# Two-layer block network with recurrent mixers, cross-attention and MLPs in split fp32

A Trainium2 kernel in Tile, and a series of changes to it. Each change is traced through the code, then its result is given.

The kernel runs two layers, each a recurrent mixer (`rglru`, then `rwkv`), a cross-attention and an MLP, with `tail` adding the residual and preparing the next input. A dry run of `network` records every weight request in `plan`; the build then lets `take` load entries ahead and split them into F32R high and low parts as far as `depth`, `ahead` and `ROOM` allow. Most matmuls are three products of such parts accumulated in PSUM, and the MLP uses seven half-size products per block in place of eight. Nearly all working tiles share the 45 slots of tag `u`, while the two large `z` tiles serve as operands and later as the accumulator `acc`. Tile orders engines and DMAs by the recorded reads and writes of each tile, and gives slots of a tag in the order of the first writes in the code.

## The kernel

This version passes the check below. Parts that the changes do not touch are left out, as marked.

~~~python
from contextlib import ExitStack
import concourse.bass as bass
import concourse.tile as tile
from concourse import mybir
from concourse.masks import make_identity
F32 = mybir.dt.float32
F32R = mybir.dt.float32r
AF = mybir.ActivationFunctionType
ALU = mybir.AluOpType
AX = mybir.AxisListType
PSUM = bass.MemoryType.PSUM
DRAM = bass.MemoryType.DRAM
BUFS = {"u": 45}
LATE = 2
FETCH = (0, 2)
HALVES = 6
START = (1, 2, 2)
UP = (2, 2)
DOWN = (2, 2)
DSUMS = {"t1": ((0, 0), (0, 1), (0, 0)), "t2": ((0, 0), (1, 1), (0, 0)),
         "t3": ((0, 1), (1, 1), (0, 1)), "t4": ((1, 0), (1, 0), (0, 0))}
ROOM = {"w": 2}
D = 1024
KT = 8
EPS = 1e-6
class Nothing:
    def __getattr__(self, name):
        return self
    def __getitem__(self, key):
        return self
    def __call__(self, *a, **k):
        return self
    def __iter__(self):
        return iter([self, self])
class Net:
    def __init__(self, ctx, tc, I, plan=None):
        self.rec = plan is None
        self.plan = [] if self.rec else plan
        self.taken = self.loaded = self.split_done = 0
        self.raws, self.parts, self.rows = {}, {}, {}
# ... lines 41 to 49 left out
        self.cpool = ctx.enter_context(tc.tile_pool(name="cp", bufs=1))
        self.up = ctx.enter_context(tc.tile_pool(name="up", bufs=1))
        self.zp = ctx.enter_context(tc.tile_pool(name="zp", bufs=1))
        self.sp = ctx.enter_context(tc.tile_pool(name="sp", bufs=24))
        self.pstack = None
        self.psum_layout(4, 0)
        self.dp = ctx.enter_context(tc.tile_pool(name="dp", bufs=1, space=DRAM))
        nc = self.nc
        self.ident = self.const([128, 128], "ident")
        if not self.rec:
            make_identity(nc, self.ident)
        self.nhalf = self.const([128, 16], "nhalf")
        nc.gpsimd.memset(self.nhalf, -0.5)
        self.mem = [self.unit() for _ in range(2)]
        for i, t in enumerate(self.mem):
            nc.sync.dma_start(t, I["mem"][0, i * 128:i * 128 + 128, :])
        self.cols()
        self.cols_fill(nc.scalar, 128)
    def pin(self, ins):
        return self.tc.keep_in_program_order(ins)
    def nm(self, s):
        self.n += 1
        return f"{s}{self.n}"
    def const(self, shape, name):
        return self.cpool.tile(shape, F32, name=name, tag=name)
    def unit(self, dt=F32, tag="u"):
        return self.up.tile([128, 1024], dt, name=self.nm(tag), tag=tag, bufs=BUFS[tag])
    def half_big(self, shape, dt=F32):
        return self.zp.tile([128] + shape, dt, name=self.nm("z"), tag="z", bufs=2)
    def big(self, shape=(8, 512)):
        return [self.half_big(list(shape)) for _ in range(2)]
    def small(self, n=4):
        return self.sp.tile([128, 4], F32, name=self.nm("s"), tag="s")[:, :n]
    def psum_layout(self, two, one):
        if self.rec:
            self.pp = self.pq = Nothing()
            return
        if self.pstack is not None:
            self.pstack.close()
        self.pstack = self.ctx.enter_context(ExitStack())
        pool = lambda n, b: self.pstack.enter_context(self.tc.tile_pool(name=self.nm(n), bufs=b, space=PSUM))
        self.pp = pool("pp", two) if two else None
        self.pq = pool("pq", one) if one else None
    def psum(self):
        return self.pp.tile([128, 1024], F32, name=self.nm("p"), tag="p")
    def bank(self):
        return self.pq.tile([128, 512], F32, name=self.nm("q"), tag="q")
    def dram(self, shape, dt=F32):
        n = self.nm("d")
        return self.dp.tile(shape, dt, name=n, tag=n)
# ... lines 100 to 105 left out
        def add(name, ap, n):
            nonlocal pos
            rows.append((ap.rearrange("a (k p) -> (a k) p", p=128), pos, n * 8))
            self.coli[name] = pos
            pos += n * 8
# ... lines 111 to 126 left out
    def cols_fill(self, queue, upto):
        nc = self.nc
        t = self.unit()
        start = self.col_rows[0][1]
        o = 0
        while self.col_rows and self.col_rows[0][1] + self.col_rows[0][2] <= upto:
            ap, pos, n = self.col_rows.pop(0)
            queue.dma_start(t[o:o + n, 0:128], ap)
            o += n
        p = self.part()
        nc.tensor.transpose(p[:, :o], t[:o, 0:128], self.ident[:o, :o])
        nc.vector.tensor_copy(self.colt[:, start:start + o], p[:, :o])
    def col(self, name, k):
        i = self.coli[name] + k
        return self.colt[:, i:i + 1]
    def colv(self, name, n=8):
        i = self.coli[name]
        return self.colt[:, i:i + n]
    def bcast(self, row):
        t = self.unit()
        self.nc.sync.dma_start(t, row.partition_broadcast(128))
        return t
    def split(self, src, h=None, l=None, view=None, eng=None):
        h = self.unit(F32R) if h is None else h
        l = self.unit(F32R) if l is None else l
# ... lines 152 to 193 left out
    def take(self, desc):
        if self.rec:
            self.plan.append(desc)
            return Nothing() if desc[0] in "dab" else (Nothing(), Nothing())
        i = self.taken
        assert self.plan[i][0] == desc[0], (self.plan[i], desc)
        self.taken += 1
        while self.within(i, self.loaded, self.depth + self.ahead):
            self.raws[self.loaded] = self.load(self.plan[self.loaded])
            self.loaded += 1
            self.advance(i)
        self.advance(i)
        return self.parts.pop(i)
    def within(self, i, j, room):
        return j < len(self.plan) and sum(ROOM.get(e[0], 1) for e in self.plan[i + 1:j + 1]) <= room
    def advance(self, i):
        while self.split_done < self.loaded and self.within(i, self.split_done, self.depth):
            j = self.split_done
            raw = self.raws.pop(j)
            kind = self.plan[j][0]
            if kind == "w":
# ... lines 215 to 219 left out
            elif kind == "b":
                self.parts[j] = self.combine_d(*self.plan[j][1:])
            else:
                self.parts[j] = self.split(raw)
            self.split_done += 1
    def part(self):
        return self.bank() if self.pq is not None else self.psum()[:, 0:512]
    def halves(self):
        if self.pq is not None:
            return [self.bank() for _ in range(2)]
        p = self.psum()
        return [p[:, 0:512], p[:, 512:1024]]
    def wf(self, w, f):
        return self.take(("f", w[:, f * 128:f * 128 + 128]))
    def wk(self, rows):
        return self.take(("k", rows if isinstance(rows, list) else [rows]))
    def mm3(self, o, a, b, first, last, **kw):
        ah, al = a
        bh, bl = b
        mm = self.nc.tensor.matmul
        mm(o, ah, bh, start=first, stop=False, **kw)
        mm(o, ah, bl, start=False, stop=False, **kw)
        mm(o, al, bh, start=False, stop=last, **kw)
    def rstd(self, src, junk, n=D, eps=EPS, ss=None):
        nc = self.nc
        if ss is None:
            ss = self.small(1)
            nc.scalar.activation(junk, src, AF.Square, accum_out=ss)
# ... lines 248 to 252 left out
    def prenorm_tile(self, x):
        o = self.unit()
        r = self.rstd(x, o)
        self.nc.vector.tensor_scalar(o, x, r, None, ALU.mult)
        return o
    def half(self, n=512, tiles=None):
        m = 1024 // n
        c = KT // m
        tiles = [self.unit(F32R) for _ in range(2 * c)] if tiles is None else tiles
        h, l = tiles[:c], tiles[c:]
        at = lambda t, k: t[k // m][:, (k % m) * n:(k % m) * n + n]
        return [(at(h, k), at(l, k)) for k in range(KT)]
    def transpose_in(self, xs, g, raw=None, dst=None):
        nc = self.nc
        n = 128 * len(xs)
        dst = self.half(n) if dst is None else dst
        for k in range(KT):
            if k % 2 == 0:
                p = self.halves()
            o = p[k % 2][:, :n]
            for i, x in enumerate(xs):
                nc.tensor.transpose(o[:, i * 128:i * 128 + 128], x[:, k * 128:k * 128 + 128], self.ident)
            gc = self.colt[:, g + k:g + k + 1]
            h, l = dst[k]
            nc.scalar.activation(h, o, AF.Copy, scale=gc)
            if raw is not None:
                nc.scalar.activation(raw(k), o, AF.Copy, scale=gc)
                nc.gpsimd.tensor_tensor(l, raw(k), h, ALU.subtract)
            else:
                nc.vector.scalar_tensor_tensor(l, o, gc, h, ALU.mult, ALU.subtract)
        return dst
    def combine_in(self, xs, hf, g, B):
        nc = self.nc
        raw = B.setdefault("raw", {})
        for k in range(KT):
            if k % 2 == 0:
                t = raw[hf, k // 2] = self.unit()
                pair = self.halves()
            o = slice((k % 2) * 512, (k % 2) * 512 + 512)
            p = pair[k % 2]
            for i, x in enumerate(xs):
                nc.tensor.transpose(p[:, i * 128:i * 128 + 128], x[:, k * 128:k * 128 + 128], self.ident)
            nc.scalar.activation(t[:, o], p, AF.Copy, scale=self.colt[:, g + k:g + k + 1])
        def parts(name, ts, big=False):
            if big:
                z = self.half_big([4, 1024], F32R)
                st = [z[:, i, :] for i in range(4)]
            else:
                st = [self.unit(F32R) for _ in range(4)]
            for i, t in enumerate(ts):
                self.split(t, st[i], st[2 + i])
            at = lambda o, k: st[o + k // 2][:, (k % 2) * 512:(k % 2) * 512 + 512]
            B[name] = [(at(0, k), at(2, k)) for k in range(4)]
        r = lambda h, j: [raw[h, 2 * j + i] for i in range(2)]
        if hf == 0:
            parts("b11", r(0, 0), True)
            parts("b21", r(0, 1), True)
            return
        b11, b21, b12, b22 = r(0, 0), r(0, 1), r(1, 0), r(1, 1)
# ... lines 312 to 343 left out
    def combine_d(self, name, g):
        f = self.rows[g]
        if name in DSUMS:
            o, x, y = DSUMS[name]
            for i in range(2):
                self.nc.gpsimd.tensor_tensor(f[o][i], f[x][i], f[y][i], ALU.subtract)
            return [self.split(f[o][0]), self.split(f[o][1], eng=self.nc.gpsimd)]
        return [self.split(t) for t in f[{"b11": (0, 0), "b21": (1, 0), "b22": (1, 1)}[name]]]
    def product(self, o, a, b, first, last):
        h, l = a
        for k in range(4):
            ks = slice(k * 128, k * 128 + 128)
            self.mm3(o, (h[:, ks], l[:, ks]), b[k], first and k == 0, last and k == 3, skip_group_check=True)
    def cphase(self, w, n, B, func, evac, ahead=2):
        nc = self.nc
        a, b = slice(0, 512), slice(512, 1024)
        st = {}
        def begin(i):
            two, first = self.take(("w", w, i))
            h, l = first
            x, z = self.part(), self.part()
            c0, c1 = self.unit(), self.unit()
            self.product(x, (h[:, a], l[:, a]), B["b11"], True, False)
            nc.scalar.copy(c0[:, a], x)
            self.product(z, (h[:, b], l[:, b]), B["b21"], True, True)
            nc.vector.tensor_add(c0[:, a], c0[:, a], z)
            st[i] = x, c0, c1, two, first
        def finish(i):
            x, c0, c1, two, first = st[i]
            st[i] = x, [], c0, c1, self.combine_w(two, first)
        def p6(x, y, c0, c1, A):
            self.product(x, A["s2"], B["t2"], False, False)
            nc.scalar.copy(c0[:, b], x)
        def p5(x, y, c0, c1, A):
            y.append(self.part())
            self.product(y[0], A["s1"], B["t1"], True, False)
            nc.scalar.copy(c1[:, b], y[0])
        def p7(x, y, c0, c1, A):
            self.product(x, A["s3"], B["t3"], False, False)
            nc.vector.tensor_add(c1[:, b], c1[:, b], x)
        def p3(x, y, c0, c1, A):
            self.product(y[0], A["s4"], B["b22"], False, True)
            nc.vector.tensor_add(c0[:, b], c0[:, b], y[0])
        def p4(x, y, c0, c1, A):
            self.product(x, A["a22"], B["t4"], False, True)
            nc.scalar.activation(c1[:, a], x, func)
        def end(i):
            c0, c1 = st.pop(i)[2:4]
            nc.scalar.activation(c0, c0, func)
            nc.scalar.activation(c1[:, b], c1[:, b], func)
            behind.append(evac(i, c0, c1))
        behind = []
        def rest():
            while behind:
                behind.pop(0)()
        def together(two, mid=lambda: None):
            for i in two:
                if i == n - 1:
                    self.depth, self.ahead = 0, 0
                begin(i)
                finish(i)
            mid()
            for step in (p5, p6, p7, p3, p4):
                for i in two:
                    step(*st[i])
            for i in two:
                end(i)
        together(range(ahead), self.catch_up)
        for i in range(ahead, n - 2):
            begin(i)
            finish(i)
            rest()
            for step in (p6, p5, p7, p3, p4):
                step(*st[i])
            end(i)
        together(range(n - 2, n), rest)
# ... lines 420 to 437 left out
    def tile_of(self, z):
        return lambda tt: z[tt // 4][:, :, (tt % 4) * 128:(tt % 4) * 128 + 128]
    def tphase(self, rows, z, post):
        zs = {}
        def zsplit(tt):
            if tt < 8:
                zs[tt] = self.split(z(tt), view=lambda t: t.rearrange("p (k t) -> p k t", t=128))
# ... lines 445 to 458 left out
    def catch_up(self):
        while self.later:
            self.later.pop(0)()
    def tail(self, grow, xsrc, xdst, nextg, raw=None, last=False, combine=False):
        nc = self.nc
        gb = self.bcast(grow)
        st = {"xs": []}
        xt = {} if combine else []
        mlp = last or raw is not None
        def turn(xs, hf):
            if combine:
                return self.combine_in(xs, hf, nextg, xt)
            xt.append(self.transpose_in(xs, nextg, None if raw is None else (lambda k: raw[hf][:, k, :])))
        todo, held = {}, {}
        def fetch(tt):
            if tt < 8 and tt not in held:
                held[tt] = self.unit()
                nc.sync.dma_start(held[tt], xsrc[tt * 128:tt * 128 + 128, :])
        def first(tt, src, ss):
            o = self.unit()
            r = self.rstd(src, o, ss=ss)
            for n in range(1 + FETCH[last]):
                fetch(tt + n)
            x = held[tt]
            def second():
                if last and tt >= HALVES:
                    for n in range(2):
                        s = slice(n * 512, n * 512 + 512)
                        y = self.unit()
                        nc.vector.scalar_tensor_tensor(y[:, s], src[:, s], r, gb[:, s], ALU.mult, ALU.mult)
                        nc.vector.tensor_add(y[:, s], y[:, s], x[:, s])
                        (nc.sync, nc.scalar)[n].dma_start(xdst[tt * 128:tt * 128 + 128, s], y[:, s])
                    return
                nc.vector.scalar_tensor_tensor(o, src, r, gb, ALU.mult, ALU.mult)
                nc.vector.tensor_add(x, o, x)
                nc.sync.dma_start(xdst[tt * 128:tt * 128 + 128, :], x)
                if last:
                    return
                rn = self.rstd(x, o)
                def third():
                    nc.vector.tensor_scalar(o, x, rn, None, ALU.mult)
                    st["xs"].append(o)
                    if tt % 4 == 3:
                        self.later.append(lambda xs=st["xs"]: turn(xs, tt // 4))
                        st["xs"] = []
                todo[tt, 2] = third
            todo[tt, 1] = second
        def post(tt, src, ss=None):
            self.catch_up()
            first(tt, src, ss)
            for t, n in ((tt - 1, 1), (tt - 2, 2)) + (((tt, 1), (tt - 1, 2), (tt, 2)) if tt == 7 or mlp and tt == 3 else ()):
                if (t, n) in todo:
                    todo.pop((t, n))()
        return post, xt
# ... lines 513 to 522 left out
    def lncol(self, layer, i):
        return self.coli["ln"] + (layer * 6 + i) * 8
    def rglru_cols(self):
# ... lines 526 to 538 left out
        nc.vector.tensor_scalar(self.gbh, self.colv("gate_b", 16), 0.5, None, ALU.mult)
    def rglru(self, xt, post):
        nc, I = self.nc, self.I
        self.rglru_cols()
# ... lines 543 to 591 left out
        def y_tiles(fs):
            def evac(f, p):
                y = self.unit()
                nc.scalar.activation(y, p, AF.Gelu_apprx_tanh, bias=self.col("b_in", f))
                ys[f] = y
            self.fphase(w_in, fs, xt, evac)
        def mix(f):
            y, h = ys.pop(f), hs.pop(f)
            for hf in range(2):
                s = slice(hf * 512, hf * 512 + 512)
                nc.vector.tensor_mul(z[hf][:, f, :], y[:, s], h[:, s])
# ... lines 603 to 611 left out
        def post_b(tt, p):
            t = self.unit()
            nc.vector.tensor_add(t, p, bb)
            post(tt, t)
# ... lines 616 to 628 left out
    def memory_out(self):
        for i, t in enumerate(self.mt_tiles):
            self.pin(self.nc.sync.dma_start(self.mtd[i], t.bitcast(F32)))
    def memory_again(self):
        tiles = [self.unit(F32R) for _ in range(4)]
        for i, t in enumerate(tiles):
            self.nc.gpsimd.dma_start(t, self.mtd[i])
        self.mt = self.half(256, tiles)
# ... lines 637 to 662 left out
    def kv_flush(self):
        if self.kv_store is not None:
            d, t = self.kv_store
            self.pin(self.nc.sync.dma_start(d, t[:, 0:512]))
            self.kv_store = None
    def kv_load(self, layer):
# ... lines 669 to 680 left out
        return kt, vt
    def xattn(self, layer, xt, post):
        nc, I = self.nc, self.I
        q = {}
        def evac(f, p):
            q[f] = self.split(p)
# ... lines 687 to 717 left out
        def flip(e):
# ... lines 719 to 723 left out
            return self.split(p)
        def values(hd, hf, pt):
            ph, pl = pt
            p = self.psum()
            for j in range(2):
                c = slice(hd * 256 + j * 128, hd * 256 + j * 128 + 128)
                for mt in range(2):
                    s = slice(mt * 512, mt * 512 + 512)
                    vh, vl = vt[mt]
                    self.mm3(p[:, j * 512:j * 512 + 512], (vh[:, c], vl[:, c]), (ph[:, s], pl[:, s]), mt == 0, mt == 1)
            nc.scalar.copy(z[hf][:, 2 * hd:2 * hd + 2, :], p.rearrange("p (j t) -> p j t", t=512))
# ... lines 735 to 745 left out
    def mlp(self, layer, xt, raw, post, late=None):
# ... lines 747 to 750 left out
        def out(i, c0, c1):
# ... lines 752 to 764 left out
                nc.gpsimd.dma_start(to[:, 3:5], half(st[0]))
                tt(s3, r11, r21, ALU.subtract)
                tt(s4, r12, s2, ALU.subtract)
                nc.gpsimd.dma_start(to[:, 5:7], half(st[1]))
            return sums
        self.depth, self.ahead = UP
        self.psum_layout(0, 8)
        rest = self.cphase(up, 16, xt, AF.Relu, out)
        self.depth, self.ahead = DOWN
        acc = self.big((4, 1024))
        raw += [t.rearrange("p t (k c) -> p (t k) c", c=512) for t in acc]
        left, right = slice(0, 512), slice(512, 1024)
        steps = (("p1", 0, "b11", "x", True, False, ((0, left, True),)),
                 ("p2", 1, "b21", "z", True, True, ((0, left, False),)),
                 ("p5", 3, "t1", "y", True, False, ((1, right, True),)),
                 ("p6", 4, "t2", "x", False, False, ((0, right, True),)),
                 ("p3", 6, "b22", "y", False, True, ((0, right, False),)),
                 ("p7", 5, "t3", "x", False, False, ((1, right, False),)),
                 ("p4", 2, "t4", "x", False, True, ((1, left, True),)))
        W = lambda g: self.take(("d", down[g * 1024:g * 1024 + 1024, :], g))
        W(0)
        for g in range(4):
            if late is not None and g == LATE:
                late()
            ps = {}
            for n, (name, qa, qb, bank, begins, ends, to) in enumerate(steps):
                if n == 5 and g < 3:
                    W(g + 1)
                A = self.take(("a", g, qa))
                B = self.take(("b", qb, g))
                for p in range(4):
                    if begins:
                        ps[bank, p] = self.bank()
                    o = ps[bank, p]
                    for j in range(4):
                        at = slice((j % 2) * 512 + p * 128, (j % 2) * 512 + p * 128 + 128)
                        bt = slice((j % 2) * 512, (j % 2) * 512 + 512)
                        self.mm3(o, [t[:, at] for t in A[j // 2]], [t[:, bt] for t in B[j // 2]],
                                 begins and j == 0, ends and j == 3, skip_group_check=True)
                    for e, s, new in to:
                        to_ = acc[e][:, p, s]
                        if new and g == 0:
                            nc.scalar.copy(to_, o)
                        else:
                            nc.vector.tensor_add(to_, to_, o)
                    if g == 3 and name == "p3":
                        post(p, acc[0][:, p, :])
                    if g == 3 and name == "p7" and layer == 1 and p == 3:
                        sq = [self.small(1) for _ in range(2)]
                        nc.scalar.activation(self.unit()[:, right], acc[1][:, 3, right], AF.Square, accum_out=sq[0])
                    if g == 3 and name == "p4":
                        if layer == 1 and p == 3:
                            nc.scalar.activation(self.unit()[:, left], acc[1][:, 3, left], AF.Square, accum_out=sq[1])
                            nc.gpsimd.tensor_tensor(sq[0], sq[0], sq[1], ALU.add)
                            post(7, acc[1][:, 3, :], sq[0])
                        else:
                            post(4 + p, acc[1][:, p, :])
                if g == 0 and n == 1:
                    rest()
SO, ST, ML, ME = (2, 5, 7, 10), (6, 7, 8, 11), (10, 9, 11, 14), (12, 10, 13, 16)
DA = (2, 1)
LD = 6
POST = lambda nc: nc.vector
LC = 0.5 * 0.6065306597126334
def rwkv_consts(self):
    nc = self.nc
    c = self.const
    self.omu = c([128, 48], "omu")
    nc.vector.tensor_scalar(self.omu, self.colv("mu", 48), -1.0, 1.0, ALU.mult, ALU.add)
    self.w0h = c([128, 8], "w0h")
    nc.vector.tensor_scalar(self.w0h, self.colv("w0"), 0.5, None, ALU.mult)
    self.a0h = c([128, 8], "a0h")
    nc.vector.tensor_scalar(self.a0h, self.colv("a0"), 0.5, None, ALU.mult)
    self.kah = c([128, 8], "kah")
    nc.vector.tensor_scalar(self.kah, self.colv("k_a"), 0.5, None, ALU.mult)
    self.kam = c([128, 8], "kam")
    nc.vector.tensor_scalar(self.kam, self.colv("k_a"), -1.0, 1.0, ALU.mult, ALU.add)
    self.ind = c([128, 2], "ind")
    nc.gpsimd.memset(self.ind, 0.0)
    nc.gpsimd.memset(self.ind[0:64, 0:1], 1.0)
    nc.gpsimd.memset(self.ind[64:128, 1:2], 1.0)
    self.id64 = c([128, 64], "id64")
    nc.vector.tensor_add(self.id64, self.ident[:, 0:64], self.ident[:, 64:128])
    self.mask1 = c([128, 128], "mask1")
    nc.gpsimd.memset(self.mask1, 1.0)
    self.mask2 = c([128, 64], "mask2")
    nc.gpsimd.memset(self.mask2, 1.0)
    for h in range(2):
        r = slice(h * 64, h * 64 + 64)
        nc.gpsimd.affine_select(self.mask1[r, 0:64], self.mask1[r, 0:64], pattern=[[1, 64]], base=0,
                                channel_multiplier=-1, compare_op=ALU.is_ge, fill=0.0)
        nc.gpsimd.affine_select(self.mask2[r, :], self.mask2[r, :], pattern=[[1, 64]], base=-1,
                                channel_multiplier=-1, compare_op=ALU.is_ge, fill=0.0)
    self.db = c([128, 256], "db")
    self.pc = c([128, 128], "pc")
    self.ones = c([128, 128], "ones")
    nc.gpsimd.memset(self.ones, 0.0)
    for h in range(2):
        nc.gpsimd.memset(self.ones[h * 64:h * 64 + 64, h * 64:h * 64 + 64], 1.0)
def rwkv_make_mix(self, X, i, hf):
# ... lines 865 to 877 left out
    return out
def rwkv_lora_weights(self, parts):
    nc = self.nc
    raw = self.unit()
    rv = raw.rearrange("p (k c) -> p k c", c=128)
    now, prev = self.unit(), self.unit()
    o = 0
    for w, mu, n in parts:
        cs = slice(o, o + n)
        nc.sync.dma_start(rv[:, :, cs], w.rearrange("(k p) c -> p k c", p=128))
        i = self.coli["mu"] + mu * 8
        for dst, m in ((now, self.omu[:, mu * 8:mu * 8 + 8]), (prev, self.colt[:, i:i + 8])):
            nc.vector.tensor_tensor(dst.rearrange("p (k c) -> p k c", c=128)[:, :, cs], rv[:, :, cs],
                                    m.unsqueeze(2).broadcast_to([128, 8, n]), ALU.mult)
        o += n
    return [self.split(t) for t in (prev, now)]
def rwkv_early(self):
    rwkv_consts(self)
    I = self.I
    return rwkv_lora_weights(self, [(I["b_w1"][0], 1, 64), (I["b_a1"][0], 4, 64)])
def rwkv(self, X, xt, lw_wa, post):
    nc, I = self.nc, self.I
    mm = nc.tensor.matmul
    hgd = self.dram([128, 1024])
    Vd = self.dram([1024, 2, 512])
    XTd = self.dram([128, 8, 1024])
    G1d, G2d = (self.dram([128, 8, 1024]) for _ in range(2))
    Pd = self.dram([1024, 1024])
    MVd, STd = (self.dram([128, 8, 2, 1024]) for _ in range(2))
    Mod = self.dram([8, 2, 32, 16, 32])
    Ld = self.dram([4, 2, 2, 2, 16, 32, 32])
    Xd = self.dram([4, 2, 2, 2, 16, 32, 32])
    Xnd = self.dram([8, 2, 16, 32, 32])
    self.psum_layout(2, 4)
    lw_g = rwkv_lora_weights(self, [(I["b_g1"][0], 5, 128)])
    maps = [(lw_wa, self.unit(), self.unit()), (lw_g, self.unit(), self.unit())]
    raw = self.unit()
    nc.sync.dma_start(raw[0:64, :], I["b_w2"][0])
    nc.sync.dma_start(raw[64:128, :], I["b_a2"][0])
    wa2 = self.split(raw)
    xk = []
    for hf in range(2):
        o = hf * 512
        for lw, sh, hid in maps:
            ps = [self.bank() for _ in range(2)]
            for (wh, wl), p in zip(lw, ps):
                for k in range(KT):
                    ks = slice(k * 128, k * 128 + 128)
                    self.mm3(p, (wh[:, ks], wl[:, ks]), xt[hf][k], k == 0, k == KT - 1)
            nc.scalar.copy(sh[:, o:o + 512], ps[0])
            nc.vector.tensor_add(hid[:, o + 1:o + 512], ps[1][:, 1:], sh[:, o:o + 511])
            if hf:
                nc.vector.tensor_add(hid[:, 512:513], ps[1][:, 0:1], sh[:, 511:512])
            else:
                nc.vector.tensor_copy(hid[:, 0:1], ps[1][:, 0:1])
        if hf:
            h = maps[0][2]
            nc.scalar.activation(h[0:64, :], h[0:64, :], AF.Tanh)
            hwa = self.split(h)
        self.catch_up()
        xk.append(rwkv_make_mix(self, X, 2, hf))
    h = maps[1][2]
    nc.scalar.activation(h, h, AF.Tanh, scale=0.5)
    nc.vector.tensor_scalar(h, h, 0.5, 0.5, ALU.mult, ALU.add)
    nc.sync.dma_start(hgd, h)
    d01 = self.unit()
    nc.gpsimd.memset(d01, 1.0)
    nc.gpsimd.memset(d01[:, ::64], 0.0)
    ch = lambda t: t.rearrange("p (c t) -> p c t", t=64)
    hr = [slice(0, 64), slice(64, 128)]
    dk, st_k, mg, sol, ld, sm = {}, {}, {}, {}, {}, {}
    def decay(f):
        cs = slice(f * 128, f * 128 + 128)
        c1 = lambda t: t[:, f:f + 1]
        lw, a = self.unit(), self.unit()
        for t, r, b in ((lw, slice(0, 64), self.w0h), (a, slice(64, 128), self.a0h)):
            for hf in range(2):
                s = slice(hf * 512, hf * 512 + 512)
                p = self.bank()
                self.mm3(p, (wa2[0][r, cs], wa2[1][r, cs]), (hwa[0][r, s], hwa[1][r, s]), True, True)
                nc.scalar.activation(t[:, s], p, AF.Tanh, bias=c1(b), scale=0.5)
        nc.vector.tensor_scalar(lw, lw, -LC, -LC, ALU.mult, ALU.add)
        nc.vector.tensor_scalar(a, a, 0.5, 0.5, ALU.mult, ALU.add)
        IP = self.unit()
        nc.vector.tensor_tensor_scan(IP, d01, lw, 0.0, ALU.mult, ALU.add)
        P = lw
        nc.scalar.activation(P, IP, AF.Exp)
        nc.scalar.activation(IP, IP, AF.Exp, scale=-1.0)
        nc.sync.dma_start(Pd[cs, :], P)
        nc.gpsimd.tensor_copy(self.pc.rearrange("p (c q) -> p c q", q=8)[:, :, f], P[:, 63::64])
        dk[f] = a, P, IP
    def prep(f, pk):
        cs = slice(f * 128, f * 128 + 128)
        c1 = lambda t: t[:, f:f + 1]
        a, P, IP = dk.pop(f)
        kk = self.unit()
        nc.scalar.activation(kk, pk, AF.Copy, scale=self.col("k_k", f))
        kp = self.unit()
        nc.vector.tensor_scalar(kp, a, self.col("k_a", f), c1(self.kam), ALU.mult, ALU.add)
        nc.vector.tensor_mul(kp, kp, pk)
        sq = self.unit()
        nc.scalar.activation(sq, kk, AF.Square)
        nc.vector.tensor_mul(a, a, kk)
        at = kk
        nc.vector.scalar_tensor_tensor(ch(at)[:, :, 1:], ch(kk)[:, :, 1:], -1.0, ch(P)[:, :, :63], ALU.mult, ALU.mult)
        nc.vector.tensor_scalar(at[:, ::64], kk[:, ::64], -1.0, None, ALU.mult)
        nc.sync.dma_start(MVd[:, f, 0, :], at)
        nc.vector.tensor_mul(a, a, IP)
        nc.vector.tensor_mul(kp, kp, IP)
        for h in range(2):
            nc.sync.dma_start(STd[hr[h], f, h, :], a[hr[h], :])
            nc.sync.dma_start(STd[hr[h], f, 1 - h, :], kp[hr[h], :])
        st_k[f] = sq, a, at
    def sums(f):
        ps = sm[f] = self.bank()
        for tt in range(8):
            self.between.append(lambda tt=tt: mm(ps[:, tt * 2:tt * 2 + 2], st_k[f][0][:, tt * 128:tt * 128 + 128], self.ind,
                                                 start=True, stop=True))
    def gram(f):
        sq, a, at = st_k.pop(f)
        ps = sm.pop(f)
        d2 = self.sp.tile([128, 16], F32, name=self.nm("d2"), tag="d2", bufs=3)
        nc.vector.tensor_scalar(d2.rearrange("p (h t) -> p h t", h=2), ps[:, 0:16].rearrange("p (t h) -> p h t", h=2), 1e-24, None, ALU.max)
        nc.vector.reciprocal(d2, d2)
        for par in range(2):
# ... lines 1003 to 1007 left out
        for e in range(2):
            pg = self.bank()
            for c in range(8):
                s = slice(c * 64, c * 64 + 64)
                sc = slice(e * 512 + c * 64, e * 512 + c * 64 + 64)
                for h in range(2):
                    rs = slice(h * 64, h * 64 + 64)
                    mm(pg[rs, s], a[rs, sc], at[rs, sc], start=True, stop=True)
            nc.vector.tensor_tensor(mt[:, e * 512:e * 512 + 512].rearrange("p (t a i) -> p t a i", a=2, i=64),
                                    pg.rearrange("p (t a i) -> p t a i", a=2, i=64),
                                    dv[:, e * 4:e * 4 + 4].unsqueeze(3).broadcast_to([128, 4, 2, 64]), ALU.mult)
        for h in range(2):
            for b in range(2):
                rs = slice(h * 64 + b * 32, h * 64 + b * 32 + 32)
                nc.sync.dma_start(Ld[f // 2, b, f % 2, h].rearrange("c s t -> s c t"), ch(mt)[rs, :, b * 32:b * 32 + 32])
            nc.sync.dma_start(Mod[f, h], ch(mt)[h * 64:h * 64 + 32, :, 32:64])
    def solve(q):
        L, xt_, tmp = (self.unit() for _ in range(3))
        nc.sync.dma_start(L, Ld[q].rearrange("b q h c s t -> (b q h c) (s t)"))
        Lv = L.rearrange("p (s t) -> p s t", t=32)
        nc.gpsimd.memset(xt_, 0.0)
        nc.gpsimd.memset(xt_[:, ::33], 1.0)
        xv_ = xt_.rearrange("p (j t) -> p j t", t=32)
        for s in range(31):
            n, m = s + 1, 31 - s
            tv = tmp[:, :n * m].rearrange("p (j t) -> p j t", t=m)
            nc.gpsimd.tensor_tensor(tv, xv_[:, 0:n, s:s + 1].broadcast_to([128, n, m]),
                                    Lv[:, s:s + 1, s + 1:].broadcast_to([128, n, m]), ALU.mult)
            nc.gpsimd.tensor_tensor(xv_[:, 0:n, s + 1:], xv_[:, 0:n, s + 1:], tv, ALU.add)
        nc.gpsimd.tensor_copy(tmp[0:64].rearrange("p (s j) -> p s j", j=32), xt_[0:64].rearrange("p (j s) -> p s j", s=32))
        sol[q] = xt_, tmp
    def solve_store(q):
        xt_, tmp = sol.pop(q)
        nc.sync.dma_start(Xd[q].rearrange("b q h c s t -> (b q h c) (s t)"), xt_)
        nc.sync.dma_start(Xnd[2 * q:2 * q + 2].rearrange("q h c s t -> (q h c) (s t)"), tmp[0:64])
    def merge_load(q):
        for f in (2 * q, 2 * q + 1):
            XT = self.unit()
            nc.gpsimd.memset(XT, 0.0)
            XN = self.unit()
            xc = ch(XT)
            for h in range(2):
                for b in range(2):
                    rs = slice(h * 64 + b * 32, h * 64 + b * 32 + 32)
                    nc.sync.dma_start(xc[rs, :, b * 32:b * 32 + 32], Xd[q, b, f % 2, h].rearrange("c s t -> s c t"))
                nc.sync.dma_start(XN[h * 64:h * 64 + 32, 0:512].rearrange("p (c t) -> p c t", t=32), Xnd[f, h].rearrange("c s t -> s c t"))
                nc.sync.dma_start(XN[h * 64:h * 64 + 32, 512:1024].rearrange("p (c t) -> p c t", t=32), Mod[f, h])
            mg[f] = XN, XT
    def merge(q):
        for f in (2 * q, 2 * q + 1):
            XN, XT = mg.pop(f)
            xc = ch(XT)
            r0 = [slice(h * 64, h * 64 + 32) for h in range(2)]
            r1 = [slice(h * 64 + 32, h * 64 + 64) for h in range(2)]
            ps = self.bank()
            for c in range(16):
                s = slice(c * 32, c * 32 + 32)
                for h in range(2):
                    mm(ps[r1[h], s], XN[r0[h], 512 + c * 32:544 + c * 32], XN[r0[h], s], start=True, stop=True, tile_position=(h * 64, h * 64 + 32))
            for h in range(2):
                nc.scalar.copy(XN[r1[h], 512:1024], ps[r1[h], :])
            ps = self.bank()
            for c in range(16):
                s = slice(c * 32, c * 32 + 32)
                for h in range(2):
                    mm(ps[r0[h], s], XN[r1[h], 512 + c * 32:544 + c * 32], xc[r1[h], c, 32:64],
                       start=True, stop=True, tile_position=(h * 64 + 32, h * 64))
            for h in range(2):
                nc.scalar.copy(xc[r0[h], :, 32:64], ps[r0[h], :].rearrange("p (c t) -> p c t", t=32))
            nc.sync.dma_start(XTd[:, f, :], XT)
    def aside(step):
        for fn, steps in ((solve_store, ST), (merge, ME), (merge_load, ML), (solve, SO)):
            if step in steps:
                fn(steps.index(step))
    self.depth, self.ahead = DA
    xr, xv = [], []
    for f in range(8):
        decay(f)
        if f == 7:
            self.later.append(lambda: xr.append(rwkv_make_mix(self, X, 0, 0)))
        if f:
            sums(f - 1)
# ... lines 1090 to 1092 left out
        aside(f)
    xr.append(rwkv_make_mix(self, X, 0, 1))
    def early(f):
        ld[f] = self.unit()
        nc.sync.dma_start(ld[f], Pd[f * 128:f * 128 + 128, :])
    def evac_r(f, p):
        r = ld.pop(f)
        nc.vector.tensor_mul(r, r, p)
        nc.sync.dma_start(MVd[:, f, 1, :], r)
# ... lines 1102 to 1122 left out
    def evac_v(f, p):
# ... lines 1124 to 1151 left out
        for src, dst in ((g1, G1d), (vt, G2d)):
            for h in range(2):
                nc.sync.dma_start(dst[(f % 2) * 64:(f % 2) * 64 + 64, (f // 2) * 2 + h, :], src[h * 64:h * 64 + 64, :])
    def early(f):
        cs = slice(f * 128, f * 128 + 128)
        ld[f] = [self.unit() for _ in range(2)]
        nc.sync.dma_start(ld[f][0], MVd[:, f, 1, :])
        for h in range(2):
            nc.sync.dma_start(ld[f][1][hr[h], :], STd[hr[h], f, 1 - h, :])
# ... lines 1161 to 1243 left out
    def post_mean(c):
        s = cst[c]
        s["n"] = mean, var = [self.sp.tile([128, 8], F32, name=self.nm("g8"), tag="g8", bufs=8) for _ in range(2)]
        nc.vector.tensor_reduce(mean, yq(s["y"][:, 0:512]), op=ALU.add, axis=AX.X)
        nc.gpsimd.tensor_scalar(mean, mean, -1.0 / 64, 0.0, ALU.mult, ALU.add)
# ... lines 1249 to 1257 left out
    def post_norm(c):
        s = cst[c]
        y = s["y"]
        mean, var = s["n"]
        POST(nc).tensor_tensor(yq(y[:, 0:512]), yq(y[:, 0:512]), over(var), ALU.mult)
# ... lines 1263 to 1289 left out
    for c in range(16):
# ... lines 1291 to 1300 left out
        Y = yp.rearrange("p (q i) -> p q i", i=64)
# ... lines 1302 to 1357 left out
def network(net, I, out):
    x = [I["x"][0]] + [net.dram([1024, 1024]) for _ in range(5)] + [out[0]]
    early = []
    g = lambda l, i: I["ln_gains"][l, i]
    net.memory()
    net.memkv(0, START[0])
    net.cols_fill(net.nc.gpsimd, 256)
    xt = net.head(x[0], net.lncol(0, 0), beside=START[1:])
    net.memory_out()
    net.memkv(0, 8 - sum(START))
    net.cols_fill(net.nc.gpsimd, 328)
    post, nxt = net.tail(g(0, 1), x[0], x[1], net.lncol(0, 2))
    net.rglru(xt, post)
    for l in range(2):
        if l == 1:
            xt = nxt
            post, nxt = net.tail(g(1, 1), x[3], x[4], net.lncol(1, 2))
            rwkv(net, raw, xt, early[0], post)
        post, xt = net.tail(g(l, 3), x[3 * l + 1], x[3 * l + 2], net.lncol(l, 4), combine=True)
        net.xattn(l, nxt, post)
        raw = []
        if l == 0:
            post, nxt = net.tail(g(0, 5), x[2], x[3], net.lncol(1, 0), raw=raw)
        else:
            post, nxt = net.tail(g(1, 5), x[5], x[6], None, last=True)
        net.mlp(l, xt, raw, post, (lambda: early.append(rwkv_early(net))) if l == 0 else None)
def kernel(**inputs):
    import numpy as np
    import concourse.bacc as bacc
    from concourse.bass_utils import run_bass_kernel_spmd
    nc = bacc.Bacc("TRN2", target_bir_lowering=False, num_devices=1, dynamic_dma_scratch_size=2048)
    arrays, I = {}, {}
    for name in inputs:
        a = np.ascontiguousarray(inputs[name])
        arrays["in_" + name] = a
        I[name] = nc.dram_tensor("in_" + name, a.shape, mybir.dt.from_np(a.dtype), kind="ExternalInput").ap()
    out = nc.dram_tensor("out", (1, 1024, 1024), F32, kind="ExternalOutput").ap()
    dry = Net(None, None, I)
    network(dry, I, out)
    with tile.TileContext(nc, schedule_with_timeline_sim=True) as tc:
        with ExitStack() as ctx:
            network(Net(ctx, tc, I, dry.plan), I, out)
    r = run_bass_kernel_spmd(nc, [arrays], core_ids=[0])
    return r.results[0]["out"]
~~~

## The check

Each version is built for the chip and then run in the instruction-level simulator with its race detector on. The run must end, and the outputs must be finite and agree with the reference within bounds. A version can fail by a data race (a PSUM bank conflict among them), a semaphore race, a deadlock, NaN or inf, wrong values, a read of memory that it has not written, or a refusal by the build. The simulator fills memory that was never written with NaN and refuses most reads of bytes that still belong to an earlier tile. Tile gives a tile its slot at its first write; tiles of one tag take their slots in the order in which the code first writes them, while other ready work may be reordered; a deadlock over slots is found when the kernel is built.

## Change 1, to the kernel above

~~~diff
--- before.py
+++ after.py
@@ -19,7 +19,7 @@
 DOWN = (2, 2)
 DSUMS = {"t1": ((0, 0), (0, 1), (0, 0)), "t2": ((0, 0), (1, 1), (0, 0)),
          "t3": ((0, 1), (1, 1), (0, 1)), "t4": ((1, 0), (1, 0), (0, 0))}
-ROOM = {"w": 2}
+ROOM = {"w": 2, "d": 0}
 D = 1024
 KT = 8
 EPS = 1e-6
@@ -224,11 +224,6 @@
             self.split_done += 1
     def part(self):
         return self.bank() if self.pq is not None else self.psum()[:, 0:512]
-    def halves(self):
-        if self.pq is not None:
-            return [self.bank() for _ in range(2)]
-        p = self.psum()
-        return [p[:, 0:512], p[:, 512:1024]]
     def wf(self, w, f):
         return self.take(("f", w[:, f * 128:f * 128 + 128]))
     def wk(self, rows):
@@ -268,8 +263,8 @@
         dst = self.half(n) if dst is None else dst
         for k in range(KT):
             if k % 2 == 0:
-                p = self.halves()
-            o = p[k % 2][:, :n]
+                p = self.psum()
+            o = p[:, (k % 2) * 512:(k % 2) * 512 + n]
             for i, x in enumerate(xs):
                 nc.tensor.transpose(o[:, i * 128:i * 128 + 128], x[:, k * 128:k * 128 + 128], self.ident)
             gc = self.colt[:, g + k:g + k + 1]
@@ -287,9 +282,9 @@
         for k in range(KT):
             if k % 2 == 0:
                 t = raw[hf, k // 2] = self.unit()
-                pair = self.halves()
+                pair = self.psum()
             o = slice((k % 2) * 512, (k % 2) * 512 + 512)
-            p = pair[k % 2]
+            p = pair[:, o]
             for i, x in enumerate(xs):
                 nc.tensor.transpose(p[:, i * 128:i * 128 + 128], x[:, k * 128:k * 128 + 128], self.ident)
             nc.scalar.activation(t[:, o], p, AF.Copy, scale=self.colt[:, g + k:g + k + 1])
@@ -361,7 +356,7 @@
         def begin(i):
             two, first = self.take(("w", w, i))
             h, l = first
-            x, z = self.part(), self.part()
+            x, z = [self.psum()[:, a] for _ in range(2)]
             c0, c1 = self.unit(), self.unit()
             self.product(x, (h[:, a], l[:, a]), B["b11"], True, False)
             nc.scalar.copy(c0[:, a], x)
@@ -375,7 +370,7 @@
             self.product(x, A["s2"], B["t2"], False, False)
             nc.scalar.copy(c0[:, b], x)
         def p5(x, y, c0, c1, A):
-            y.append(self.part())
+            y.append(self.psum()[:, a])
             self.product(y[0], A["s1"], B["t1"], True, False)
             nc.scalar.copy(c1[:, b], y[0])
         def p7(x, y, c0, c1, A):
@@ -398,8 +393,6 @@
                 behind.pop(0)()
         def together(two, mid=lambda: None):
             for i in two:
-                if i == n - 1:
-                    self.depth, self.ahead = 0, 0
                 begin(i)
                 finish(i)
             mid()
@@ -768,45 +761,41 @@
                 nc.gpsimd.dma_start(to[:, 5:7], half(st[1]))
             return sums
         self.depth, self.ahead = UP
-        self.psum_layout(0, 8)
         rest = self.cphase(up, 16, xt, AF.Relu, out)
         self.depth, self.ahead = DOWN
         acc = self.big((4, 1024))
         raw += [t.rearrange("p t (k c) -> p (t k) c", c=512) for t in acc]
         left, right = slice(0, 512), slice(512, 1024)
-        steps = (("p1", 0, "b11", "x", True, False, ((0, left, True),)),
-                 ("p2", 1, "b21", "z", True, True, ((0, left, False),)),
-                 ("p5", 3, "t1", "y", True, False, ((1, right, True),)),
-                 ("p6", 4, "t2", "x", False, False, ((0, right, True),)),
-                 ("p3", 6, "b22", "y", False, True, ((0, right, False),)),
-                 ("p7", 5, "t3", "x", False, False, ((1, right, False),)),
-                 ("p4", 2, "t4", "x", False, True, ((1, left, True),)))
+        steps = (("p1", 0, "b11", left, True, False, ((0, left, True),)),
+                 ("p2", 1, "b21", right, True, True, ((0, left, False),)),
+                 ("p5", 3, "t1", right, True, False, ((1, right, True),)),
+                 ("p6", 4, "t2", left, False, False, ((0, right, True),)),
+                 ("p3", 6, "b22", right, False, True, ((0, right, False),)),
+                 ("p7", 5, "t3", left, False, False, ((1, right, False),)),
+                 ("p4", 2, "t4", left, False, True, ((1, left, True),)))
         W = lambda g: self.take(("d", down[g * 1024:g * 1024 + 1024, :], g))
         W(0)
         for g in range(4):
             if late is not None and g == LATE:
                 late()
-            ps = {}
+            ps = [self.psum() for _ in range(4)]
             for n, (name, qa, qb, bank, begins, ends, to) in enumerate(steps):
                 if n == 5 and g < 3:
                     W(g + 1)
                 A = self.take(("a", g, qa))
                 B = self.take(("b", qb, g))
                 for p in range(4):
-                    if begins:
-                        ps[bank, p] = self.bank()
-                    o = ps[bank, p]
                     for j in range(4):
                         at = slice((j % 2) * 512 + p * 128, (j % 2) * 512 + p * 128 + 128)
                         bt = slice((j % 2) * 512, (j % 2) * 512 + 512)
-                        self.mm3(o, [t[:, at] for t in A[j // 2]], [t[:, bt] for t in B[j // 2]],
+                        self.mm3(ps[p][:, bank], [t[:, at] for t in A[j // 2]], [t[:, bt] for t in B[j // 2]],
                                  begins and j == 0, ends and j == 3, skip_group_check=True)
                     for e, s, new in to:
-                        to_ = acc[e][:, p, s]
+                        o = acc[e][:, p, s]
                         if new and g == 0:
-                            nc.scalar.copy(to_, o)
+                            nc.scalar.copy(o, ps[p][:, bank])
                         else:
-                            nc.vector.tensor_add(to_, to_, o)
+                            nc.vector.tensor_add(o, o, ps[p][:, bank])
                     if g == 3 and name == "p3":
                         post(p, acc[0][:, p, :])
                     if g == 3 and name == "p7" and layer == 1 and p == 3:
~~~

The change runs `transpose_in`, `combine_in`, `cphase` and the down rounds of `mlp` on two-bank `psum()` tiles, drops `halves` and the `psum_layout(0, 8)` call, gives "d" no room and keeps `depth` and `ahead` through the last blocks. Two things are to be checked: whether `pp` in `mlp` has tiles enough for all that is live, and whether the earlier prefetch fits the `u` slots.

A `psum()` tile of `[128, 1024]` fp32 is two of the eight 2 KiB banks. In `together`, `z` ends with its `tensor_add`, so two `x` and two `y[0]` are live: four tiles, what `psum_layout(4, 0)` makes. A down round also takes four. When block 15 is taken, only block 14's `x` and `z` are needed, so this place does not stop the build.

For `u`, that `take` now runs with `depth` and `ahead` at 2. Next in `plan` are "d", "a", "b", "a", "b" with rooms 0, 1, 1, 1, 1. Held already: 20 for `t1` to `t4` and `b22`, `gb` 1, `down` 8, block 15's raws 2, block 14's `c0` 1 and its `s4` and `a22` at least 2 (four parts of 512 columns), block 13's `c0` and `c1` 2; together at least 36. The second "a" loads 2, the first splits into 4, and `b11` begins with 2: at least 44. The second split of `b11` needs two slots and has at most one.

Block 14 frees none of the slots counted for it until `p5` writes `c1`, block 15's operands come from `finish(15)`, and block 13 waits for `rest` in `mid()`. All three are later in the tag's order, so the circle closes.

Verdict: it deadlocks.

Result: the version deadlocked.

~~~text
DeadlockException: Deadlock detected!
Tile u1117_7344 (needed by I-7346, InstTensorCopy from kernel.py::153) is waiting for a slot of tag 'u' of pool 'up' (bufs=45); all of that tag's slots are held by u1068_7122, u1069_7123, u1072_7130, u1073_7131, u1074_7134, u1075_7135, u1076_7138, u1077_7139, u1078_7142, u1079_7143, u1082_7148, u1083_7149, u1100_7283, u1106_7321, u1107_7322, u1108_7325, u1109_7328, u1110_7329, u1111_7332, u1112_7333, u1113_7336, u1114_7337, u1115_7340, u1116_7341, u801_5271, u844_5439, u845_5440, u846_5441, u847_5442, u850_5453, u851_5454, u852_5455, u853_5456, u854_5461, u855_5462, u856_5463, u857_5464, u858_ [cut]
If the tiles on a line above must be live at the same time, raise bufs= for their tag or give some of them another tag.
[cut]
~~~

## Change 2, to the kernel above

~~~diff
--- before.py
+++ after.py
@@ -19,7 +19,7 @@
 DOWN = (2, 2)
 DSUMS = {"t1": ((0, 0), (0, 1), (0, 0)), "t2": ((0, 0), (1, 1), (0, 0)),
          "t3": ((0, 1), (1, 1), (0, 1)), "t4": ((1, 0), (1, 0), (0, 0))}
-ROOM = {"w": 2}
+ROOM = {"w": 2, "d": 0}
 D = 1024
 KT = 8
 EPS = 1e-6
@@ -398,8 +398,6 @@
                 behind.pop(0)()
         def together(two, mid=lambda: None):
             for i in two:
-                if i == n - 1:
-                    self.depth, self.ahead = 0, 0
                 begin(i)
                 finish(i)
             mid()
~~~

The change gives a "d" entry of the plan a room of 0 and no longer sets `depth` and `ahead` to 0 before the last block of `cphase`. Two things are to be checked: whether the `u` tiles that `take` and `advance` then write earlier can all get slots in code order, and whether each "a" load brought forward reads sums that `out` has already stored.

At the `take` of block 15, `within` sums 0, 1, 2, 3, 4 over "d", "a", "b", "a", "b". With `depth + ahead` = 4 the second "a" is loaded, 2 tiles; with `depth` = 2 the first "a" is split into 4 and `combine_d` splits the two tiles of `b11` into 4. In code order these come before block 15's `c0`. Slots already held are: `t1` to `t4` and `b22` 5 × 4 = 20 (the `z` slots hold `b11` and `b21` of `B`), `gb` 1, the four quadrants of `down` 8, block 15's raws 2, block 14's `c0` 1 and its `s4` and `a22` at least 2 (four parts of 512 columns), block 13's `c0` and `c1` 2. That is at least 36; 36 + 2 + 4 + 2 = 44, and the second split of `b11` wants two more, at least 46 where there are 45.

None can be freed first. `p3` and `p4` of block 14 need `c1`, first written in `p5`; block 15 reads all five moving operands after `finish(15)`; block 13's `sums` runs in `mid()`. Each stands behind that split.

The other place concerns values of the "a" loads. The build stops on slots before any value is read.

Verdict: it deadlocks.

Result: the version deadlocked.

~~~text
DeadlockException: Deadlock detected!
Tile u1122_7352 (needed by I-7354, InstTensorCopy from kernel.py::153) is waiting for a slot of tag 'u' of pool 'up' (bufs=45); all of that tag's slots are held by u1073_7130, u1074_7131, u1077_7138, u1078_7139, u1079_7142, u1080_7143, u1081_7146, u1082_7147, u1083_7150, u1084_7151, u1087_7156, u1088_7157, u1105_7291, u1111_7329, u1112_7330, u1113_7333, u1114_7336, u1115_7337, u1116_7340, u1117_7341, u1118_7344, u1119_7345, u1120_7348, u1121_7349, u801_5271, u849_5447, u850_5448, u851_5449, u852_5450, u855_5461, u856_5462, u857_5463, u858_5464, u859_5469, u860_5470, u861_5471, u862_5472, u863_ [cut]
If the tiles on a line above must be live at the same time, raise bufs= for their tag or give some of them another tag.
[cut]
~~~

## Change 3, to the kernel above

~~~diff
--- before.py
+++ after.py
@@ -277,6 +277,7 @@
             nc.scalar.activation(h, o, AF.Copy, scale=gc)
             if raw is not None:
                 nc.scalar.activation(raw(k), o, AF.Copy, scale=gc)
+            if raw is not None and k % 2:
                 nc.gpsimd.tensor_tensor(l, raw(k), h, ALU.subtract)
             else:
                 nc.vector.scalar_tensor_tensor(l, o, gc, h, ALU.mult, ALU.subtract)
@@ -784,8 +785,8 @@
         W = lambda g: self.take(("d", down[g * 1024:g * 1024 + 1024, :], g))
         W(0)
         for g in range(4):
-            if late is not None and g == LATE:
-                late()
+            if late and g >= LATE:
+                late.pop(0)()
             ps = {}
             for n, (name, qa, qb, bank, begins, ends, to) in enumerate(steps):
                 if n == 5 and g < 3:
@@ -895,7 +896,9 @@
     rwkv_consts(self)
     I = self.I
     return rwkv_lora_weights(self, [(I["b_w1"][0], 1, 64), (I["b_a1"][0], 4, 64)])
-def rwkv(self, X, xt, lw_wa, post):
+def rwkv_gate(self):
+    return rwkv_lora_weights(self, [(self.I["b_g1"][0], 5, 128)])
+def rwkv(self, X, xt, lw_wa, lw_g, post):
     nc, I = self.nc, self.I
     mm = nc.tensor.matmul
     hgd = self.dram([128, 1024])
@@ -909,7 +912,6 @@
     Xd = self.dram([4, 2, 2, 2, 16, 32, 32])
     Xnd = self.dram([8, 2, 16, 32, 32])
     self.psum_layout(2, 4)
-    lw_g = rwkv_lora_weights(self, [(I["b_g1"][0], 5, 128)])
     maps = [(lw_wa, self.unit(), self.unit()), (lw_g, self.unit(), self.unit())]
     raw = self.unit()
     nc.sync.dma_start(raw[0:64, :], I["b_w2"][0])
@@ -945,7 +947,7 @@
     nc.gpsimd.memset(d01[:, ::64], 0.0)
     ch = lambda t: t.rearrange("p (c t) -> p c t", t=64)
     hr = [slice(0, 64), slice(64, 128)]
-    dk, st_k, mg, sol, ld, sm = {}, {}, {}, {}, {}, {}
+    dk, st_k, mg, sol, ld, sm, xts = {}, {}, {}, {}, {}, {}, {}
     def decay(f):
         cs = slice(f * 128, f * 128 + 128)
         c1 = lambda t: t[:, f:f + 1]
@@ -1372,7 +1374,7 @@
         if l == 1:
             xt = nxt
             post, nxt = net.tail(g(1, 1), x[3], x[4], net.lncol(1, 2))
-            rwkv(net, raw, xt, early[0], post)
+            rwkv(net, raw, xt, *early, post)
         post, xt = net.tail(g(l, 3), x[3 * l + 1], x[3 * l + 2], net.lncol(l, 4), combine=True)
         net.xattn(l, nxt, post)
         raw = []
@@ -1380,7 +1382,7 @@
             post, nxt = net.tail(g(0, 5), x[2], x[3], net.lncol(1, 0), raw=raw)
         else:
             post, nxt = net.tail(g(1, 5), x[5], x[6], None, last=True)
-        net.mlp(l, xt, raw, post, (lambda: early.append(rwkv_early(net))) if l == 0 else None)
+        net.mlp(l, xt, raw, post, [lambda: early.append(rwkv_early(net)), lambda: early.append(rwkv_gate(net))] if l == 0 else None)
 def kernel(**inputs):
     import numpy as np
     import concourse.bacc as bacc
~~~

The change splits the `l` subtraction of `transpose_in` between GpSimd and Vector by the parity of `k`, builds `lw_g` in a second `late` step of `mlp`, and adds an unused `xts`. Two things are to be checked: whether `early` holds `lw_wa` and then `lw_g` when `rwkv` is called, and whether the `u` slots suffice with the tiles of `lw_g` live from `mlp` onward.

`network` makes `early = []` on each call, so the dry run and the build each have their own list. In layer 0's `mlp`, `late.pop(0)()` runs at `g` = 2 and 3: `rwkv_early`, then `rwkv_gate`. `rwkv(net, raw, xt, *early, post)` therefore fills `X, xt, lw_wa, lw_g, post` in that order, and `self.omu` exists one round before the gate reads it. Layer 1 passes `None`.

`rwkv_lora_weights` writes `raw`, `now`, `prev` and four split tiles; four stay. Round 3 skips `W(g + 1)`, so one `down` group of 8 is resident. With `gb` 1, `lw_wa` 4, the gate's 7, current `A` and `B` 8, two entries split ahead 8 and a raw "a" 2, the sum is 38 of 45. At "p3", with 8 weight tiles and 4 `down` tiles left for `t4`, four `o` and four `x` make 39. At "p4", `A` and `B` 8, next entries 6, `xt` 8, `o` 8, `x` 4, weights 8 and `gb` make 43.

For even `k`, Vector forms `o` times `gc` minus `h`, the same difference that GpSimd forms from `raw(k)`.

Verdict: it passes the check.

Result: the version passed the check.

## Change 4, on top of change 3

This one passes the check and is taken as given; a later change starts from it.

~~~diff
--- before.py
+++ after.py
@@ -947,7 +947,7 @@
     nc.gpsimd.memset(d01[:, ::64], 0.0)
     ch = lambda t: t.rearrange("p (c t) -> p c t", t=64)
     hr = [slice(0, 64), slice(64, 128)]
-    dk, st_k, mg, sol, ld, sm, xts = {}, {}, {}, {}, {}, {}, {}
+    dk, st_k, mg, sol, ld, sm = {}, {}, {}, {}, {}, {}
     def decay(f):
         cs = slice(f * 128, f * 128 + 128)
         c1 = lambda t: t[:, f:f + 1]
~~~

## Change 5, on top of change 4

~~~diff
--- before.py
+++ after.py
@@ -277,7 +277,6 @@
             nc.scalar.activation(h, o, AF.Copy, scale=gc)
             if raw is not None:
                 nc.scalar.activation(raw(k), o, AF.Copy, scale=gc)
-            if raw is not None and k % 2:
                 nc.gpsimd.tensor_tensor(l, raw(k), h, ALU.subtract)
             else:
                 nc.vector.scalar_tensor_tensor(l, o, gc, h, ALU.mult, ALU.subtract)
~~~

The change computes `l` in `transpose_in` on GpSimd as `raw(k)` minus `h` for every `k` when `raw` is given, where even `k` used Vector on `o`. Two things are to be checked: whether `raw(k)` holds the same scaled values as `o` times `gc` when the subtraction reads it, and whether every read of `acc` that `raw` overlays comes before `raw(k)` is written.

For each `k` two ScalarE activations read the same `o` with `AF.Copy, scale=gc`: one writes `h`, the other `raw(k)`, which is fp32 in `acc`. So `raw(k)` minus `h` is `o` times `gc` minus `h`, the value Vector formed. Tile sees the subtraction read both tiles and makes GpSimd wait for both writes. All three operands lie in SBUF; the PSUM tile `o`, which the Trainium skill's PSUM page puts out of GpSimd's reach, is not among them.

The view `"p t (k c) -> p (t k) c"` puts `raw[hf][:, k, :]` on `acc[hf][:, k // 2, :]`. In round 3 the last writer of `acc[0]` is "p3"; "p7" and "p4" write `acc[1]`. `post(0)` to `post(3)` read `acc[0]` in `first` and `second`, and at `tt == 3` the tuple runs every pending step. `turn` for half 0 runs in the `catch_up` of `post(4)`, after those reads in the code. For half 1, `post(7)` issues the last reads and only queues `turn`. Tile thus holds each write of `raw(k)` behind the reads.

Verdict: it passes the check.

Result: the version passed the check.

## Change 6, on top of change 3

This one passes the check and is taken as given; later changes start from it.

~~~diff
--- before.py
+++ after.py
@@ -1,4 +1,4 @@
-from contextlib import ExitStack
+from contextlib import ExitStack, contextmanager
 import concourse.bass as bass
 import concourse.tile as tile
 from concourse import mybir
@@ -67,6 +67,14 @@
         self.cols_fill(nc.scalar, 128)
     def pin(self, ins):
         return self.tc.keep_in_program_order(ins)
+    @contextmanager
+    def behind(self):
+        with ExitStack() as stack:
+            if not self.rec:
+                last = {i.engine: i for i in self.nc.cur_bb.bb.instructions}
+                for i in last.values():
+                    stack.enter_context(self.tc.issue_after(i))
+            yield
     def nm(self, s):
         self.n += 1
         return f"{s}{self.n}"
@@ -822,7 +830,9 @@
                             post(4 + p, acc[1][:, p, :])
                 if g == 0 and n == 1:
                     rest()
-SO, ST, ML, ME = (2, 5, 7, 10), (6, 7, 8, 11), (10, 9, 11, 14), (12, 10, 13, 16)
+SL, SO, ST = (6, 7, 9, 11), (7, 8, 10, 12), (12, 10, 12, 14)
+ML, ME, MS = (13, 11, 13, 15), (14, 12, 14, 16), (15, 13, 15, 17)
+SE = [lambda nc: nc.gpsimd] + [lambda nc: nc.vector] * 3
 DA = (2, 1)
 LD = 6
 POST = lambda nc: nc.vector
@@ -966,7 +976,7 @@
         nc.scalar.activation(P, IP, AF.Exp)
         nc.scalar.activation(IP, IP, AF.Exp, scale=-1.0)
         nc.sync.dma_start(Pd[cs, :], P)
-        nc.gpsimd.tensor_copy(self.pc.rearrange("p (c q) -> p c q", q=8)[:, :, f], P[:, 63::64])
+        nc.scalar.copy(self.pc.rearrange("p (c q) -> p c q", q=8)[:, :, f], P[:, 63::64])
         dk[f] = a, P, IP
     def prep(f, pk):
         cs = slice(f * 128, f * 128 + 128)
@@ -979,13 +989,13 @@
         nc.vector.tensor_mul(kp, kp, pk)
         sq = self.unit()
         nc.scalar.activation(sq, kk, AF.Square)
-        nc.vector.tensor_mul(a, a, kk)
+        nc.gpsimd.tensor_tensor(a, a, kk, ALU.mult)
         at = kk
         nc.vector.scalar_tensor_tensor(ch(at)[:, :, 1:], ch(kk)[:, :, 1:], -1.0, ch(P)[:, :, :63], ALU.mult, ALU.mult)
         nc.vector.tensor_scalar(at[:, ::64], kk[:, ::64], -1.0, None, ALU.mult)
         nc.sync.dma_start(MVd[:, f, 0, :], at)
-        nc.vector.tensor_mul(a, a, IP)
-        nc.vector.tensor_mul(kp, kp, IP)
+        nc.gpsimd.tensor_tensor(a, a, IP, ALU.mult)
+        nc.gpsimd.tensor_tensor(kp, kp, IP, ALU.mult)
         for h in range(2):
             nc.sync.dma_start(STd[hr[h], f, h, :], a[hr[h], :])
             nc.sync.dma_start(STd[hr[h], f, 1 - h, :], kp[hr[h], :])
@@ -1023,12 +1033,16 @@
                 rs = slice(h * 64 + b * 32, h * 64 + b * 32 + 32)
                 nc.sync.dma_start(Ld[f // 2, b, f % 2, h].rearrange("c s t -> s c t"), ch(mt)[rs, :, b * 32:b * 32 + 32])
             nc.sync.dma_start(Mod[f, h], ch(mt)[h * 64:h * 64 + 32, :, 32:64])
+    def solve_load(q):
+        sol[q] = [self.unit() for _ in range(3)]
+        L, xt_, tmp = sol[q]
+        nc.sync.dma_start(L, Ld[q].rearrange("b q h c s t -> (b q h c) (s t)"))
+        SE[q](nc).memset(xt_, 0.0)
+        SE[q](nc).memset(xt_[:, ::33], 1.0)
     def solve(q):
-        L, xt_, tmp = (self.unit() for _ in range(3))
-        nc.sync.dma_start(L, Ld[q].rearrange("b q h c s t -> (b q h c) (s t)"))
+        L, xt_, tmp = sol[q]
+        eng = SE[q](nc)
         Lv = L.rearrange("p (s t) -> p s t", t=32)
-        nc.gpsimd.memset(xt_, 0.0)
-        nc.gpsimd.memset(xt_[:, ::33], 1.0)
         xv_ = xt_.rearrange("p (j t) -> p j t", t=32)
         for s in range(31):
             n, m = s + 1, 31 - s
@@ -1045,7 +1059,7 @@
     def merge_load(q):
         for f in (2 * q, 2 * q + 1):
             XT = self.unit()
-            nc.gpsimd.memset(XT, 0.0)
+            nc.vector.memset(XT, 0.0)
             XN = self.unit()
             xc = ch(XT)
             for h in range(2):
@@ -1076,11 +1090,16 @@
                        start=True, stop=True, tile_position=(h * 64 + 32, h * 64))
             for h in range(2):
                 nc.scalar.copy(xc[r0[h], :, 32:64], ps[r0[h], :].rearrange("p (c t) -> p c t", t=32))
-            nc.sync.dma_start(XTd[:, f, :], XT)
+            xts[f] = XT
+    def merge_store(q):
+        for f in (2 * q, 2 * q + 1):
+            nc.sync.dma_start(XTd[:, f, :], xts.pop(f))
     def aside(step):
-        for fn, steps in ((solve_store, ST), (merge, ME), (merge_load, ML), (solve, SO)):
-            if step in steps:
-                fn(steps.index(step))
+        for fn, steps in ((merge_store, MS), (merge, ME), (merge_load, ML), (solve_store, ST), (solve, SO), (solve_load, SL)):
+            for q in range(4):
+                if steps[q] == step:
+                    with self.behind():
+                        fn(q)
     self.depth, self.ahead = DA
     xr, xv = [], []
     for f in range(8):
~~~

## Change 7, on top of change 6

~~~diff
--- before.py
+++ after.py
@@ -1037,8 +1037,8 @@
         sol[q] = [self.unit() for _ in range(3)]
         L, xt_, tmp = sol[q]
         nc.sync.dma_start(L, Ld[q].rearrange("b q h c s t -> (b q h c) (s t)"))
-        SE[q](nc).memset(xt_, 0.0)
-        SE[q](nc).memset(xt_[:, ::33], 1.0)
+        nc.gpsimd.memset(xt_, 0.0)
+        nc.gpsimd.memset(xt_[:, ::33], 1.0)
     def solve(q):
         L, xt_, tmp = sol[q]
         eng = SE[q](nc)
@@ -1047,19 +1047,18 @@
         for s in range(31):
             n, m = s + 1, 31 - s
             tv = tmp[:, :n * m].rearrange("p (j t) -> p j t", t=m)
-            nc.gpsimd.tensor_tensor(tv, xv_[:, 0:n, s:s + 1].broadcast_to([128, n, m]),
-                                    Lv[:, s:s + 1, s + 1:].broadcast_to([128, n, m]), ALU.mult)
-            nc.gpsimd.tensor_tensor(xv_[:, 0:n, s + 1:], xv_[:, 0:n, s + 1:], tv, ALU.add)
-        nc.gpsimd.tensor_copy(tmp[0:64].rearrange("p (s j) -> p s j", j=32), xt_[0:64].rearrange("p (j s) -> p s j", s=32))
-        sol[q] = xt_, tmp
+            eng.tensor_tensor(tv, xv_[:, 0:n, s:s + 1].broadcast_to([128, n, m]),
+                              Lv[:, s:s + 1, s + 1:].broadcast_to([128, n, m]), ALU.mult)
+            eng.tensor_tensor(xv_[:, 0:n, s + 1:], xv_[:, 0:n, s + 1:], tv, ALU.add)
+        eng.tensor_copy(tmp[0:64].rearrange("p (s j) -> p s j", j=32), xt_[0:64].rearrange("p (j s) -> p s j", s=32))
     def solve_store(q):
-        xt_, tmp = sol.pop(q)
+        L, xt_, tmp = sol.pop(q)
         nc.sync.dma_start(Xd[q].rearrange("b q h c s t -> (b q h c) (s t)"), xt_)
         nc.sync.dma_start(Xnd[2 * q:2 * q + 2].rearrange("q h c s t -> (q h c) (s t)"), tmp[0:64])
     def merge_load(q):
         for f in (2 * q, 2 * q + 1):
             XT = self.unit()
-            nc.vector.memset(XT, 0.0)
+            nc.gpsimd.memset(XT, 0.0)
             XN = self.unit()
             xc = ch(XT)
             for h in range(2):
@@ -1096,10 +1095,9 @@
             nc.sync.dma_start(XTd[:, f, :], xts.pop(f))
     def aside(step):
         for fn, steps in ((merge_store, MS), (merge, ME), (merge_load, ML), (solve_store, ST), (solve, SO), (solve_load, SL)):
-            for q in range(4):
-                if steps[q] == step:
-                    with self.behind():
-                        fn(q)
+            if step in steps:
+                with self.behind():
+                    fn(steps.index(step))
     self.depth, self.ahead = DA
     xr, xv = [], []
     for f in range(8):
~~~

The change runs each `solve` on the engine that `SE` names, moves the memsets to GpSimd, keeps three tiles in `sol[q]`, and makes `aside` pick `q` by `steps.index(step)`. Two things are to be checked: whether the three-tile `sol[q]` reaches `solve_store` with `xt_` and `tmp` complete, and whether `aside` runs each function for all four values of `q`.

`solve_load` stores three tiles in `sol[q]`, `solve` unpacks three and leaves the entry, and `solve_store` pops `L, xt_, tmp`. The memsets on GpSimd, the load of `L` and the chain on `eng` touch the same tiles, so Tile orders them, and the stores wait for the last write of `xt_` and `tmp`. For each `q` whose `solve_store` is called, this place holds.

`aside` now calls each function at most once per step, with `steps.index(step)`, which is the first match. `SL` and `SO` hold four distinct numbers each. `ST` is (12, 10, 12, 14), so step 12 yields 0 and never 2. `ML` repeats 13, `ME` repeats 14 and `MS` repeats 15, each at positions 0 and 2.

So `solve_store(2)`, `merge_load(2)`, `merge(2)` and `merge_store(2)` are never issued. No dictionary lookup fails, since the whole chain for `q` = 2 from `solve_store(2)` on is missing. `merge_store(2)` is what writes `XTd[:, 4, :]` and `XTd[:, 5, :]`; those two of eight planes are never written, and reading `XTd` over all `f` brings in the simulator's NaN.

Verdict: it produces NaN or inf.

Result: the version produced NaN or inf.

~~~text
NonfiniteError: d1590_9998 has 32768 nan elements, 25%
~~~

## Change 8, on top of change 6

~~~diff
--- before.py
+++ after.py
@@ -1037,8 +1037,8 @@
         sol[q] = [self.unit() for _ in range(3)]
         L, xt_, tmp = sol[q]
         nc.sync.dma_start(L, Ld[q].rearrange("b q h c s t -> (b q h c) (s t)"))
-        SE[q](nc).memset(xt_, 0.0)
-        SE[q](nc).memset(xt_[:, ::33], 1.0)
+        nc.gpsimd.memset(xt_, 0.0)
+        nc.gpsimd.memset(xt_[:, ::33], 1.0)
     def solve(q):
         L, xt_, tmp = sol[q]
         eng = SE[q](nc)
@@ -1047,19 +1047,18 @@
         for s in range(31):
             n, m = s + 1, 31 - s
             tv = tmp[:, :n * m].rearrange("p (j t) -> p j t", t=m)
-            nc.gpsimd.tensor_tensor(tv, xv_[:, 0:n, s:s + 1].broadcast_to([128, n, m]),
-                                    Lv[:, s:s + 1, s + 1:].broadcast_to([128, n, m]), ALU.mult)
-            nc.gpsimd.tensor_tensor(xv_[:, 0:n, s + 1:], xv_[:, 0:n, s + 1:], tv, ALU.add)
-        nc.gpsimd.tensor_copy(tmp[0:64].rearrange("p (s j) -> p s j", j=32), xt_[0:64].rearrange("p (j s) -> p s j", s=32))
-        sol[q] = xt_, tmp
+            eng.tensor_tensor(tv, xv_[:, 0:n, s:s + 1].broadcast_to([128, n, m]),
+                              Lv[:, s:s + 1, s + 1:].broadcast_to([128, n, m]), ALU.mult)
+            eng.tensor_tensor(xv_[:, 0:n, s + 1:], xv_[:, 0:n, s + 1:], tv, ALU.add)
+        eng.tensor_copy(tmp[0:64].rearrange("p (s j) -> p s j", j=32), xt_[0:64].rearrange("p (j s) -> p s j", s=32))
     def solve_store(q):
-        xt_, tmp = sol.pop(q)
+        L, xt_, tmp = sol.pop(q)
         nc.sync.dma_start(Xd[q].rearrange("b q h c s t -> (b q h c) (s t)"), xt_)
         nc.sync.dma_start(Xnd[2 * q:2 * q + 2].rearrange("q h c s t -> (q h c) (s t)"), tmp[0:64])
     def merge_load(q):
         for f in (2 * q, 2 * q + 1):
             XT = self.unit()
-            nc.vector.memset(XT, 0.0)
+            nc.gpsimd.memset(XT, 0.0)
             XN = self.unit()
             xc = ch(XT)
             for h in range(2):
~~~

The change runs each `solve` on the engine that `SE` names, moves the memsets of `xt_` and `XT` to GpSimd, and keeps three tiles in `sol[q]` until `solve_store`. Two things are to be checked: whether the chain on `eng` starts after the memsets of `xt_` and the load of `L`, and whether `sol[q]` is made, unpacked and popped as three tiles for every `q`.

`solve_load` issues the load of `L` and both GpSimd memsets of `xt_` under `SL`, (6, 7, 9, 11); `solve` follows under `SO`, (7, 8, 10, 12), one step later for every `q`. `SE` names GpSimd for `q` = 0 and Vector for 1 to 3. The first multiply reads `xv_` and `Lv`, views of `xt_` and `L`, so Tile makes `eng` wait for the memsets and the DMA, whichever engine it is. Within the chain the add reads `tv` and rewrites `xv_` in place; those accesses are tracked too. The Trainium skill's VectorE page gives `tensor_tensor` no 2-port mode, so no half-split order disturbs the in-place add, and both inputs start at partition 0.

`sol[q]` is a list of three; `solve` unpacks three and no longer replaces the entry; `solve_store` pops three under `ST`, (12, 10, 12, 14), later than `SO` for each `q`. `aside` still loops `for q in range(4):`, so the repeated 12 serves both 0 and 2. Keeping `L` in the list holds no slot, because a slot is released after the last access. The memset of `XT` on GpSimd still precedes the DMAs into `xc`.

Verdict: it passes the check.

Result: the version passed the check.
